# Transformer stack with differential attention, latent attention, and modulated mixer layers

A Trainium2 kernel in Tile, and a series of changes to it. Each change is traced through the code, then its result is given.

The kernel runs a stack of layers on a 1024 by 1024 activation: differential attention in `layer0`, latent attention in `layer1`, then mixer and feed-forward parts. Products on TensorE use operands split into a high and a low F32R part, three matmuls for each pair in `mm3`, and PSUM results are evacuated by ScalarE and VectorE. Work is written as Python generators: `merge` alternates one head's attention with fill work, namely the projections for that head and the next and the steps of `modulation`, which builds scale, shift and gate columns. SBUF tiles come from tagged pools with fixed slot counts (`SBUF_TAGS`), PSUM tiles from the tags `s`, `m` and `f`. Data dependencies are turned into semaphore waits automatically, and a tile whose tag is full waits until an earlier tile of that tag has had its last access.

## The inputs

The reference program's inputs, by name, type and shape:

~~~text
x: float32 [1, 1024, 1024]
c: float32 [1, 1024]
positions: int32 [1, 1024]
ada_w0: float32 [1024, 3072]
ada_b0: float32 [3072]
norm_g0: float32 [1024]
w_in0: float32 [1024, 4096]
lam_q1: float32 [64]
lam_k1: float32 [64]
lam_q2: float32 [64]
lam_k2: float32 [64]
subln_g: float32 [128]
w_out0: float32 [1024, 1024]
ada_w1: float32 [1024, 3072]
ada_b1: float32 [3072]
norm_g1: float32 [1024]
w_in1: float32 [1024, 1728]
q_a_norm_g: float32 [384]
w_q_b: float32 [384, 1536]
kv_a_norm_g: float32 [256]
w_kv_b: float32 [256, 2048]
w_out1: float32 [1024, 1024]
final_norm_g: float32 [1024]
c_2: float32 [1, 1024]
positions_2: int32 [1, 1024]
w_ada_2: float32 [1, 1024, 6144]
b_ada_2: float32 [1, 6144]
g_mix_2: float32 [1, 1024]
w_in_2: float32 [1, 1024, 2816]
g_sgu_2: float32 [1, 256]
w_sp_2: float32 [1, 4, 128, 128]
b_sp_2: float32 [1, 4, 128]
w_out_2: float32 [1, 1024, 1024]
g_ffn_2: float32 [1, 1024]
w_up_2: float32 [1, 1024, 5632]
conv_w_2: float32 [1, 3, 5632]
conv_b_2: float32 [1, 5632]
w_down_2: float32 [1, 2816, 1024]
g_final_2: float32 [1024]
~~~

## The kernel

This version passes the check below. Parts that the changes do not touch are left out, as marked.

~~~python
import math
from contextlib import ExitStack
from itertools import chain
import concourse.bass as bass
import concourse.tile as tile
from concourse import mybir
from concourse.masks import make_identity
F32 = mybir.dt.float32
F32R = mybir.dt.float32r
I32 = mybir.dt.int32
AF = mybir.ActivationFunctionType
ALU = mybir.AluOpType
AX = mybir.AxisListType.X
PSUM = bass.MemoryType.PSUM
DRAM = bass.MemoryType.DRAM
S = 1024
D = 1024
EPS = 1e-6
BIG = 1e30
ZMAX = 41.0
HP_A = HP_M = HP_C = HP_B = 0
LEAD = 0
ROPE_INV = [10000.0 ** (-i / 32.0) for i in range(32)]
SBUF_TAGS = {
    "h4": (4096, 16),
    "kk": (4096, 4),
    "qq": (4096, 4),
    "ab": (4096, 2),
    "pt": (8192, 4),
    "e": (4096, 3),
    "v": (8192, 1),
    "z": (4096, 2),
    "wr": (2048, 2),
    "wh": (4096, 2),
    "wl": (4096, 2),
    "tb": (4096, 2),
    "t2": (2048, 3),
    "tf": (2048, 3),
}
def alternate(a, b):
    for _ in a:
        next(b, None)
        yield
    yield from b
def drain(g):
    for _ in g:
        pass
def ahead(tc, gen, offset):
    if not offset:
        yield from gen
        return
    while True:
        with tc.high_priority(offset):
            x = next(gen, drain)
        if x is drain:
            return
        yield x
def some(g, n):
    for _ in range(n):
        if next(g, drain) is drain:
            return
        yield
def merge(main, fill):
    for _ in range(LEAD):
        next(fill, None)
    for _ in main:
        next(fill, None)
    drain(fill)
def pace(main, total, early, fill, n):
    w = done = 0
    for x in main:
        w += x or 1
        if next(early, 0) == 0:
            while done < n * w / total:
                next(fill, None)
                done += 1
    drain(early)
    drain(fill)
class Net:
    def __init__(self, ctx, tc, a, stop=None):
        self.tc, self.nc, self.a, self.stop = tc, tc.nc, a, stop
        self.pools = {
            t: ctx.enter_context(tc.tile_pool(name=f"p_{t}", bufs=n)) for t, (_, n) in SBUF_TAGS.items()
        }
        self.cst = ctx.enter_context(tc.tile_pool(name="cst", bufs=1))
        self.sm = ctx.enter_context(tc.tile_pool(name="sm", bufs=4))
        self.ps_s = ctx.enter_context(tc.tile_pool(name="ps_s", bufs=2, space=PSUM))
        self.ps_m = ctx.enter_context(tc.tile_pool(name="ps_m", bufs=2, space=PSUM))
        self.dr = ctx.enter_context(tc.tile_pool(name="dr", bufs=1, space=DRAM))
        self.n = 0
        self.mod = {}
    def t(self, tag, shape, dt=F32):
        self.n += 1
        return self.pools[tag].tile(shape, dt, tag=tag, name=f"{tag}_{self.n}")
    def pm(self, shape=(128, 512), tag="m"):
        self.n += 1
        return self.ps_m.tile(list(shape), F32, tag=tag, name=f"{tag}_{self.n}")
    def pS(self, shape=(128, 1024)):
        self.n += 1
        return self.ps_s.tile(list(shape), F32, tag="s", name=f"s_{self.n}")
    def c(self, shape, name, dt=F32):
        return self.cst.tile(shape, dt, tag=name, name=name)
    def small(self, cols, tag):
        self.n += 1
        bufs = {"nm": 3, "sum": 4, "lse": 2, "ld": 1, "al": 2, "ss": 1}[tag]
        return self.sm.tile([128, cols], F32, tag=tag, name=f"{tag}_{self.n}", bufs=bufs)
    def scratch(self, shape, name):
        return self.dr.tile(shape, F32, tag=name, name=name)
    def lo(self, lo, src, hi, eng=None):
        (eng or self.nc.vector).tensor_sub(lo, src, hi.bitcast(F32))
    def wblock(self, src, k, m, lo_eng=None):
        return self.wload([src], k, m, lo_eng)
    def wload(self, srcs, k, m, lo_eng=None):
# ... lines 114 to 117 left out
        for k0 in range(0, k, step):
            n = min(step, k - k0)
            raw = self.t("wr", [128, n, m])
            for i, src in enumerate(srcs):
                nc.sync.dma_start(
                    raw[:, :, i * mm:(i + 1) * mm],
                    src[k0 * 128:(k0 + n) * 128].rearrange("(k p) m -> p k m", p=128))
            h = hi[:, k0:k0 + n]
            nc.scalar.copy(h, raw)
            self.lo(lo[:, k0:k0 + n], raw, h, lo_eng or nc.gpsimd)
        return [(hi[:, i], lo[:, i]) for i in range(k)]
    def mm3(self, out, ws, rs, start=True, stop=True):
        n, last = 0, 3 * len(ws) - 1
        for (wh, wl), (rh, rl) in zip(ws, rs):
            for l, r in ((wh, rh), (wh, rl), (wl, rh)):
                self.nc.tensor.matmul(out, l, r, start=start and n == 0, stop=stop and n == last)
                n += 1
    def setup(self):
        nc, a = self.nc, self.a
        eye = self.t("t2", [128, 128])
        make_identity(nc, eye)
        self.ident_r = self.c([128, 128], "ident_r", F32R)
        nc.scalar.copy(self.ident_r, eye)
        self.ident = self.ident_r.bitcast(F32)
        self.ones1 = self.c([128, 1], "ones_f")
        nc.vector.memset(self.ones1, 1.0)
        self.ones_r = self.c([128, 128], "ones_r", F32R)
        nc.vector.tensor_copy(self.ones_r, self.ones1.to_broadcast([128, 128]))
        self.eps = self.c([128, 1], "eps")
        nc.vector.memset(self.eps, EPS)
        self.halfpi = self.c([128, 1], "halfpi")
        nc.vector.memset(self.halfpi, math.pi / 2)
        self.inv = self.c([128, 1], "inv4")
        self.col = {}
    def columns(self, tile_name, width, names):
        nc, a = self.nc, self.a
        rows = self.t("t2", [128, 128])
        off = 0
        where = {}
        for nme in names:
            if nme.startswith("conv_w"):
                ap = a["conv_w_2"][0, int(nme[-1])]
            else:
                ap = a[nme]
                if len(ap.shape) == 2:
                    ap = ap[0]
            ap = ap.rearrange("(j p) -> j p", p=128)
            j = ap.shape[0]
            nc.sync.dma_start(rows[off:off + j], ap)
            where[nme] = (off, j)
            off += j
        ps = self.pm((128, 128))
        nc.tensor.transpose(ps[:, 0:off], rows[0:off], self.ident[0:off, 0:off])
        cols = self.c([128, width], tile_name)
        nc.vector.tensor_copy(cols[:, 0:off], ps[:, 0:off])
        for nme, (o, j) in where.items():
            self.col[nme] = cols[:, o:o + j]
    def mask_tile(self, name, op, pattern, mult):
        nc = self.nc
        m = self.t("t2", [128, 128])
        nc.gpsimd.memset(m, 0.0)
        nc.gpsimd.affine_select(m, m, pattern, op, -BIG, base=0, channel_multiplier=mult)
        out = self.c([128, 128], name, F32R)
        nc.scalar.copy(out, m)
        return out
    def rope_tables(self, nme):
        nc, a = self.nc, self.a
        inv = self.inv
        two_pi = 2 * math.pi
        c1 = 6.28125
        r1 = two_pi - c1
        c2 = float(int(r1 * 2 ** 20)) / 2 ** 20
        c3 = two_pi - c1 - c2
        magic = 12582912.0
        lim = 3.1415925
        pi = self.t("e", [128, S], I32)
        nc.sync.dma_start(pi, a[nme].to_broadcast([128, S]))
        ang = self.t("e", [128, S])
        nc.vector.tensor_copy(ang, pi)
        nc.vector.tensor_scalar_mul(ang, ang, inv[:, 0:1])
        k = pi.bitcast(F32)
        nc.vector.tensor_scalar_mul(k, ang, 1.0 / two_pi)
        nc.vector.tensor_scalar_add(k, k, magic)
        nc.vector.tensor_scalar_sub(k, k, magic)
        for cc in (c1, c2, c3):
            nc.vector.scalar_tensor_tensor(ang, k, -cc, ang, ALU.mult, ALU.add)
        nc.vector.tensor_scalar(ang, ang, lim, -lim, ALU.min, ALU.max)
        cos, sin = self.t("tb", [128, S]), self.t("tb", [128, S])
        nc.scalar.activation(k, ang, AF.Abs)
        nc.scalar.activation(cos, k, AF.Sin, bias=self.halfpi, scale=-1.0)
        nc.scalar.activation(sin, ang, AF.Sin)
        self.tabs = (cos, sin)
        self.tc.keep_in_program_order(nc.scalar.preload_act_table_set("natural_log_exp_and_others"))
    def sigmoid(self, sg, z, src):
        nc = self.nc
        nc.scalar.activation(sg, src, AF.Abs)
        nc.scalar.activation(sg, sg, AF.Exp, scale=-1.0)
        nc.scalar.activation(sg, sg, AF.Ln, bias=1.0)
        nc.vector.scalar_tensor_tensor(sg, z, 0.0, sg, ALU.min, ALU.subtract)
        nc.scalar.activation(sg, sg, AF.Exp)
    def silu_small(self, src, n, name):
        nc = self.nc
        out = self.c([128, n], name)
        t = self.small(n, "ss")
        self.sigmoid(t, src, src)
        nc.vector.tensor_mul(out, src, t)
        return out
    def modulation(self, cs, w, bcol, names, acc_tag="t2", w_tag="wr", width=512):
        nc = self.nc
        for g, nme in names:
            out = self.c([128, 8], nme)
            self.mod[nme] = out
            for c0 in range(0, 1024, width):
                acc = self.t(acc_tag, [128, width])
                for k in range(8):
                    wt = self.t(w_tag, [128, width])
                    nc.sync.dma_start(wt, w[k * 128:(k + 1) * 128, g * 1024 + c0:g * 1024 + c0 + width])
                    if k == 0:
                        nc.vector.tensor_scalar_mul(acc, wt, cs[:, 0:1])
                    else:
                        nc.vector.scalar_tensor_tensor(acc, wt, cs[:, k:k + 1], acc, ALU.mult, ALU.add)
                    if k in (1, 3, 5):
                        yield
                for i in range(0, width, 512):
                    ps = self.pm((128, 4, 128))
                    for j in range(4):
                        nc.tensor.transpose(ps[:, j], acc[:, i + j * 128:i + (j + 1) * 128], self.ident)
                    o = (c0 + i) // 128
                    nc.vector.reduce_sum(out[:, o:o + 4], ps, axis=AX)
                if c0 + width == 1024:
                    nc.vector.tensor_add(out, out, bcol[:, g * 8:(g + 1) * 8])
                yield
    def scale_col(self, g, scale, name):
        out = self.c([128, g.shape[1]], name)
        self.nc.vector.scalar_tensor_tensor(out, scale, 1.0, g, ALU.add, ALU.mult)
        return out
    def stat_acc(self, acc, x, gcol=None, first=False, eng=None):
        nc = self.nc
        if first:
            nc.scalar.activation(acc, x, AF.Square, scale=1.0 if gcol is None else gcol)
            return
        sq = self.t("tf", [128, 512])
        nc.scalar.activation(sq, x, AF.Square, scale=1.0 if gcol is None else gcol)
        (eng or nc.gpsimd).tensor_add(acc, acc, sq)
    def stat_sum(self, acc):
        nc = self.nc
        hi = self.t("t2", [128, 512], F32R)
        nc.scalar.copy(hi, acc)
        lo = self.t("tf", [128, 512], F32R)
        self.lo(lo, acc, hi)
        ps = self.pm()
        nc.tensor.matmul(ps, self.ones_r, hi, start=True, stop=False)
        nc.tensor.matmul(ps, self.ones_r, lo, start=False, stop=True)
        return ps
    def rsqrt_mean(self, out, sums, dim):
        nc = self.nc
        nc.scalar.activation(out, sums, AF.Ln, scale=1.0 / dim, bias=self.eps)
        nc.scalar.activation(out, out, AF.Exp, scale=-0.5)
        return out
    def stat_end(self, acc, dim):
        return self.rsqrt_mean(acc, self.stat_sum(acc), dim)
    def new_xt(self, tags):
        n = 8 // len(tags)
        tiles = [self.t(tag, [128, n, 512]) for tag in tags]
        return tiles, [t[:, i] for t in tiles for i in range(n)]
    def move_xt(self, xs, half, tiles, store):
        n = 8 // len(tiles)
        for g, t in enumerate(tiles):
            ap = xs[g * n * 128:(g + 1) * n * 128, half * 512:(half + 1) * 512].rearrange("(c p) t -> p c t", p=128)
            if store:
                self.nc.sync.dma_start(ap, t)
            else:
                self.nc.sync.dma_start(t, ap)
    def make_h(self, xt, rr, acol, bcol, scaled=None):
        nc = self.nc
        out = []
        for c in range(8):
            if scaled is None:
                t = self.t("tf", [128, 512])
                nc.vector.scalar_tensor_tensor(t, xt[c], acol[:, c:c + 1], rr, ALU.mult, ALU.mult)
            else:
                t = scaled[c]
            h = self.t("h4", [128, 2, 512], F32R)
            nc.scalar.activation(h[:, 0], t, AF.Identity, bias=bcol[:, c:c + 1])
            nc.vector.scalar_tensor_tensor(h[:, 1], t, bcol[:, c:c + 1], h[:, 0].bitcast(F32), ALU.add, ALU.subtract)
            out.append((h[:, 0], h[:, 1]))
        return out
    def load_x(self):
        nc, a = self.nc, self.a
        toks = []
        for i in range(8):
            tk = self.t(("kk", "qq")[i // 4], [128, 1024])
            nc.sync.dma_start(tk, a["x"][0, i * 128:(i + 1) * 128, :])
            toks.append(tk)
            if i == 0:
                nc.sync.dma_start(self.inv, a["inv4"])
                self.columns("cols_a", 88, ["c", "ada_b0", "norm_g0", "subln_g", "norm_g1", "ada_b1", "q_a_norm_g",
                                            "kv_a_norm_g", "c_2"])
        return toks
    def turn_x(self, toks, half):
        nc = self.nc
        tiles, xt = self.new_xt(("pt", "pt"))
        for c in range(8):
            ps = self.pm((128, 4, 128), "mf"[c % 2])
            for i in range(4):
                nc.tensor.transpose(ps[:, i], toks[half * 4 + i][:, c * 128:(c + 1) * 128], self.ident)
            nc.scalar.copy(xt[c], ps.rearrange("p a b -> p (a b)"))
        acc = self.t("t2", [128, 512])
        for c in range(8):
            self.stat_acc(acc, xt[c], first=c == 0)
        return tiles, xt, self.stat_end(acc, D)
    def proj(self, ws, hts, half, rows=128):
        ps = self.pm(tag="f")
        self.mm3(ps[0:rows], ws, hts[half])
        return ps
# ... lines 333 to 403 left out
    def move(self, dst, src):
        self.nc.sync.dma_start(dst.bitcast(F32), src.bitcast(F32))
    def score(self, ps, q, j, kk, ks, stop=True):
        nc = self.nc
        nc.tensor.matmul(ps, q(0, j), kk[:, ks], start=True, stop=False)
        nc.tensor.matmul(ps, q(1, j), kk[:, ks], start=False, stop=stop)
# ... lines 410 to 455 left out
    def exp_row(self, ps, scale):
        nc = self.nc
        nm = self.small(1, "nm")
        nc.vector.reduce_max(nm, ps, axis=AX, negate=True)
        nc.vector.tensor_scalar_mul(nm, nm, scale)
        e = self.t("e", [128, S])
        sm = self.small(1, "sum")
        nc.scalar.activation(e, ps, AF.Exp, bias=nm, scale=scale, accum_out=sm)
        nc.vector.reciprocal(sm, sm)
        return e, sm
    def pt_new(self, n=4):
        return [self.t("pt", [128, 4, 512], F32R) for _ in range(n)]
    def pt_fill(self, pts, p, slot, ktiles):
        nc = self.nc
        qs = slice(slot * 128, slot * 128 + 128)
        for g in range((ktiles + 3) // 4):
            n = min(4, ktiles - 4 * g)
            ps = self.pm((128, 4, 128))
            for i in range(n):
                kt = 4 * g + i
                nc.tensor.transpose(ps[:, i], p[:, kt * 128:(kt + 1) * 128], self.ident)
            hi, lo = pts[2 * g][:, 0:n, qs], pts[2 * g + 1][:, 0:n, qs]
            nc.scalar.copy(hi, ps[:, 0:n])
            self.lo(lo, ps[:, 0:n], hi)
    def pv(self, v, pts):
        ps = self.pm()
        self.mm3(ps, [(v[:, 0, k], v[:, 1, k]) for k in range(8)],
                 [(pts[2 * (k // 4)][:, k % 4], pts[2 * (k // 4) + 1][:, k % 4]) for k in range(8)])
        return ps
    def out_proj(self, w, ots, gcol, xs_in, xs_out, half, tags, stats, accs, box):
# ... lines 486 to 489 left out
        for n in range(8):
            ws = self.wblock(w[:, n * 128:(n + 1) * 128], 8, 128)
            ps = self.pm(tag="f")
            self.mm3(ps, ws, ots)
            nc.vector.scalar_tensor_tensor(xt[n], ps, gcol[:, n:n + 1], xt[n], ALU.mult, ALU.add)
            for acc, gc in zip(accs, stats):
                self.stat_acc(acc, xt[n], None if gc is None else gc[:, n:n + 1], first=n == 0, eng=nc.vector)
            yield
        if xs_out is not None:
            self.move_xt(xs_out, half, tiles, True)
    def keep_o(self, o):
        t = self.t("h4", [128, 2, 512], F32R)
        self.nc.scalar.copy(t[:, 0], o)
        self.lo(t[:, 1], o, t[:, 0])
        return t[:, 0], t[:, 1]
    def put_o(self, o, od, c, half, ots):
        if ots is None:
            self.nc.sync.dma_start(od[c, :, half * 512:half * 512 + 512], o)
        else:
            ots[half][c] = self.keep_o(o)
    def load_o(self, od, half, cs, ots, fac=None):
        nc = self.nc
        sl = slice(half * 512, half * 512 + 512)
        for c in cs:
            raw = self.t("wr", [128, 512])
            nc.sync.dma_start(raw, od[c, :, sl])
            if fac is not None and c >= 5:
                fc = self.t("wr", [128, 512])
                g = c - 5
                for e in range(2):
                    nc.sync.dma_start(
                        fc[64 * e:64 * e + 64], fac[2 * g + e:2 * g + e + 1, sl].to_broadcast([64, 512]))
                nc.vector.tensor_mul(raw, raw, fc)
            ots[c] = self.keep_o(raw)
            if c % 2:
                yield
    def last_head(self, att, w0, w1, early, loads, proj):
        w = done = 0
        for x in att:
            w += x or 1
            if w <= w0:
                if next(early, drain) is drain:
                    next(loads, None)
                    next(loads, None)
            else:
                drain(early)
                drain(loads)
                while done * w1 < 8 * (w - w0):
                    next(proj, None)
                    done += 1
        drain(proj)
    def da_attention(self, h, kk, q, box, od, ots=None):
        nc = self.nc
        def end(o, half):
            nc.vector.tensor_mul(o, o, box[1][:, half * 512:half * 512 + 512])
            self.put_o(o, od, h, half, ots)
        for half in range(2):
            pts = self.pt_new()
            for slot in range(4):
                es = []
                for s in range(2):
                    ps = self.pS()
                    for kh in range(2):
                        ks = slice(kh * 512, kh * 512 + 512)
                        self.score(ps[:, ks], q[s], half * 4 + slot, kk[s], ks)
                    es.append(self.exp_row(ps, 0.125))
                (e0, r0), (e1, r1) = es
                nc.gpsimd.tensor_scalar(e1, e1, r1, self.neglam, ALU.mult, ALU.mult)
                nc.vector.scalar_tensor_tensor(e0, e0, r0, e1, ALU.mult, ALU.add)
                self.pt_fill(pts, e0, slot, 8)
                yield
            if half and ots is None:
                end(o, 0)
            ps = self.pv(box[0], pts)
            acc = self.t("t2", [128, 512])
            self.stat_acc(acc, ps, first=True)
            o = self.t("t2", [128, 512])
            nc.scalar.activation(o, ps, AF.Copy, scale=self.subg)
            rr = self.stat_end(acc, 128)
            nc.vector.tensor_mul(o, o, rr)
            if half or ots is not None:
                end(o, half)
    def lambdas(self):
        nc, a = self.nc, self.a
        lam = []
        for i in (1, 2):
            ta, tb = self.t("t2", [128, 64]), self.t("t2", [128, 64])
            nc.sync.dma_start(ta, a[f"lam_q{i}"].rearrange("(o n) -> o n", o=1).to_broadcast([128, 64]))
            nc.sync.dma_start(tb, a[f"lam_k{i}"].rearrange("(o n) -> o n", o=1).to_broadcast([128, 64]))
            nc.vector.tensor_mul(ta, ta, tb)
            l = self.c([128, 1], f"lam{i}")
            nc.vector.reduce_sum(l, ta, axis=AX)
            nc.scalar.activation(l, l, AF.Exp)
            lam.append(l)
        lam_init = 0.8 - 0.6 * math.exp(0.0)
        self.neglam = self.c([128, 1], "neglam")
        nc.vector.tensor_sub(self.neglam, lam[1], lam[0])
        nc.vector.tensor_scalar_add(self.neglam, self.neglam, -lam_init)
        self.subg = self.c([128, 1], "subg")
        nc.vector.tensor_scalar_mul(self.subg, self.col["subln_g"], 1.0 - lam_init)
    def layer0(self):
        nc, a = self.nc, self.a
        toks = self.load_x()
        cs = self.silu_small(self.col["c"], 8, "c_act")
        self.rope_tables("positions")
        mods = lambda *names: self.modulation(cs, a["ada_w0"], self.col["ada_b0"], names, "e", "h4", 1024)
        tiles0, xt0, rr0 = self.turn_x(toks, 0)
        tiles1, xt1, rr1 = self.turn_x(toks, 1)
        drain(mods((1, "scale0")))
        acol = self.scale_col(self.col["norm_g0"], self.mod["scale0"], "acol0")
        space = [self.t("z", [128, 2, 512]), self.t("z", [128, 2, 512]), self.t("v", [128, 4, 512])]
        scaled = [t[:, i] for t in space for i in range(t.shape[1])]
        for c in range(8):
            nc.vector.scalar_tensor_tensor(scaled[c], xt0[c], acol[:, c:c + 1], rr0, ALU.mult, ALU.mult)
        drain(mods((0, "shift0")))
        shift = self.mod["shift0"]
        hts = [self.make_h(xt0, rr0, acol, shift, scaled), self.make_h(xt1, rr1, acol, shift)]
        xs0 = self.scratch([D, S], "xs0")
        for half, tiles in enumerate((tiles0, tiles1)):
            self.move_xt(xs0, half, tiles, True)
        if self.stop == "h0":
            return self.dump_h(hts)
        od = self.scratch([8, 128, S], "od0")
        w = a["w_in0"]
        def qk(h, box):
            box.append((yield from self.qk_rope(w, h * 128, 1024 + h * 128, hts)))
        def v(h, box):
            box.append((yield from self.v_tiles(w, 2048 + h * 128, 8, hts)))
        def z(h, box):
            yield from self.silu_block(w, 3072 + h * 128, hts, box)
        box = []
        drain(qk(0, box))
        self.lambdas()
        self.columns("cols_b", 56, ["b_ada_2", "final_norm_g"])
        self.columns("cols_c", 62, ["g_mix_2", "g_ffn_2", "g_sgu_2", "conv_b_2"])
        late = chain(
            self.modulation(cs, a["ada_w0"], self.col["ada_b0"], [(2, "gate0")]),
            self.modulation(cs, a["ada_w1"], self.col["ada_b1"], [(1, "scale1"), (0, "shift1"), (2, "gate1")]))
        for h in range(7):
            (kq,), box, b2 = box, [], []
            fill = alternate(chain(v(h, b2), qk(h + 1, box), z(h, b2)), some(late, 4 if h else 8))
            merge(ahead(self.tc, self.da_attention(h, *kq, b2, od), HP_A), fill)
        drain(late)
        (kq,), b2 = box, []
        self.xs1 = self.scratch([D, S], "xs1")
        ots = [[None] * 8, [None] * 8]
        acc = self.t("z", [128, 2, 512])
        xbox = [[], []]
        proj = [
            self.out_proj(a["w_out0"], ots[half], self.mod["gate0"], xs0, self.xs1, half, tags, [None], [acc[:, half]],
                          xbox[half])
            for half, tags in enumerate((("kk", "kk", "ab", "ab"), ("pt", "pt")))]
        self.last_head(
            self.da_attention(7, *kq, b2, od, ots), 4, 4, chain(v(7, b2), z(7, b2)),
            self.load_o(od, 0, range(7), ots[0]), proj[0])
        drain(self.load_o(od, 1, range(7), ots[1]))
        acol = self.scale_col(self.col["norm_g1"], self.mod["scale1"], "acol1")
        res = []
        for half in range(2):
            drain(proj[half])
            res.append(self.make_h(xbox[half][1], self.stat_end(acc[:, half], D), acol, self.mod["shift1"]))
        return res
    def lora_norm(self, w, c0, n, dim, gcol, hts, tags):
        nc = self.nc
        accs = [self.t("t2", [128, 512]) for _ in range(2)]
        raws = []
        for b in range(n):
            ws = self.wblock(w[:, c0 + b * 128:c0 + (b + 1) * 128], 8, 128)
            raw = self.t("e", [128, S])
            for half in range(2):
                ps = self.proj(ws, hts, half)
                r = raw[:, half * 512:half * 512 + 512]
                nc.vector.tensor_copy(r, ps)
                self.stat_acc(accs[half], r, first=b == 0)
            raws.append(raw)
        rrs = [self.stat_end(acc, dim) for acc in accs]
        out = [[], []]
        for b in range(n):
            for half in range(2):
                x = self.t("tf", [128, 512])
                nc.vector.scalar_tensor_tensor(
                    x, raws[b][:, half * 512:half * 512 + 512], gcol[:, b:b + 1], rrs[half], ALU.mult, ALU.mult)
                t = self.t(tags[(2 * b + half) % len(tags)], [128, 2, 512], F32R)
                nc.scalar.copy(t[:, 0], x)
                self.lo(t[:, 1], x, t[:, 0])
                out[half].append((t[:, 0], t[:, 1]))
        return out
    def mla_kpe(self, w, c0, hts, kd):
        nc = self.nc
        ws = self.wload([w[:, c0:c0 + 64]] * 2, 8, 128)
        kpe = self.t("e", [128, S], F32R)
        for half in range(2):
            sl = slice(half * 512, half * 512 + 512)
            ps = self.proj(ws, hts, half)
            t = self.t("tf", [128, 512])
            nc.scalar.copy(t, ps)
            sw = self.t("tf", [128, 512])
            for r in range(4):
                o = r ^ 1
# ... lines 689 to 722 left out
    def split_psum(self, ps, dst):
        self.nc.scalar.copy(dst[:, 0], ps)
        self.lo(dst[:, 1], ps, dst[:, 0])
    def mla_head(self, h, wq, wkv, qa, ckv, qpe, box):
        nc = self.nc
        ws = self.wblock(wq[:, h * 192:h * 192 + 128], 3, 128)
        qn = []
        for half in range(2):
            t = self.t("h4", [128, 2, 512], F32R)
            self.split_psum(self.proj(ws, qa, half), t)
            qn.append(t)
            yield
        qp = []
        for hl in range(2):
            t = self.t("h4", [128, S], F32R)
            nc.sync.dma_start(t.bitcast(F32), qpe[h, hl:hl + 1].to_broadcast([2, 64, S]))
            qp.append(t)
        ws = self.wblock(wkv[:, h * 256:h * 256 + 128], 2, 128)
        kn = []
        for half in range(2):
            t = self.t("h4", [128, 2, 512], F32R)
            self.split_psum(self.proj(ws, ckv, half), t)
            kn.append(t)
            yield
        box += [qn, qp, kn]
    def mla_v(self, h, wkv, ckv, box):
        box.append((yield from self.v_tiles(wkv, h * 256 + 128, 2, ckv)))
    def mla_attention(self, h, qn, qp, kn, vbox, kpe, zd, od, ots=None):
        nc = self.nc
        scale = 192.0 ** -0.5
        for half in range(2):
            pts = self.pt_new()
            z = self.t("t2", [128, 512])
            nc.sync.dma_start(z, zd[h, :, half * 512:half * 512 + 512])
            for slot in range(4):
                qi = half * 4 + slot
                ql = slice(slot * 128, slot * 128 + 128)
                qs = slice(qi * 128, qi * 128 + 128)
                ps = self.pS()
                for kh in range(2):
                    ks = slice(kh * 512, kh * 512 + 512)
                    o = ps[:, ks]
                    q, k = qn[half], kn[kh]
                    nc.tensor.matmul(o, q[:, 0, ql], k[:, 0], start=True, stop=False)
                    nc.tensor.matmul(o, q[:, 0, ql], k[:, 1], start=False, stop=False)
                    nc.tensor.matmul(o, q[:, 1, ql], k[:, 0], start=False, stop=False)
                    nc.tensor.matmul(o, qp[0][:, qs], kpe[:, ks], start=False, stop=False)
                    nc.tensor.matmul(o, qp[1][:, qs], kpe[:, ks], start=False, stop=True)
                e, r = self.exp_row(ps, scale)
                nc.gpsimd.tensor_scalar(e, e, r, 1.0, ALU.mult, ALU.mult)
                self.pt_fill(pts, e, slot, 8)
                yield
            ps = self.pv(vbox[0], pts)
            o = self.t("t2", [128, 512])
            nc.vector.tensor_mul(o, ps, z)
            self.put_o(o, od, h, half, ots)
    def layer1(self, hts):
# ... lines 780 to 785 left out
        def zp():
            for h in range(8):
                box = []
                yield from self.silu_block(w, 704 + h * 128, hts, box)
                nc.sync.dma_start(zd[h], box[0])
        zg = zp()
        kd = self.scratch([128, S], "kd")
        qa = self.lora_norm(w, 0, 3, 384, self.col["q_a_norm_g"], hts, ("kk", "kk", "ab"))
        ckv = self.lora_norm(w, 384, 2, 256, self.col["kv_a_norm_g"], hts, ("qq",))
        qpe = self.scratch([8, 2, 64, S], "qpe")
        for g in (self.mla_kpe(w, 640, hts, kd), self.mla_qpe(a["w_q_b"], qa, qpe)):
            for _ in g:
                next(zg)
                next(zg)
        drain(zg)
        kpe = self.t("h4", [128, S], F32R)
        nc.sync.dma_start(kpe.bitcast(F32), kd)
        od = self.scratch([8, 128, S], "od1")
        cs2 = self.silu_small(self.col["c_2"], 8, "c2_act")
        mods = self.modulation(
            cs2, a["w_ada_2"][0], self.col["b_ada_2"],
            [(1, "scale_m"), (0, "shift_m"), (2, "gate_m"), (4, "scale_f"), (3, "shift_f"), (5, "gate_f")])
        def head(h, box):
            return self.mla_head(h, a["w_q_b"], a["w_kv_b"], qa, ckv, qpe, box)
        box = []
        drain(head(0, box))
        for h in range(7):
            cur, box, vbox = box, [], []
            fill = alternate(chain(self.mla_v(h, a["w_kv_b"], ckv, vbox), head(h + 1, box)), some(mods, 8))
            merge(ahead(self.tc, self.mla_attention(h, *cur, vbox, kpe, zd, od), HP_M), fill)
        drain(mods)
        m2 = self.mod
        for nme in ("gate_m", "gate_f"):
            nc.vector.tensor_scalar_add(m2[nme], m2[nme], 1.0)
        fg = self.col["final_norm_g"]
        acol = self.scale_col(self.col["g_mix_2"], m2["scale_m"], "acol2")
        acol_f = self.c([128, 8], "acol2f")
        nc.vector.tensor_mul(acol_f, acol, fg)
        self.xs2 = self.scratch([D, S], "xs2")
        cur, vbox = box, []
        ots = [[None] * 8, [None] * 8]
        accs = [self.t("z", [128, 2, 512]) for _ in range(2)]
        xbox = [[], []]
        proj = [
            self.out_proj(a["w_out1"], ots[half], m2["gate1"], self.xs1, None, half, tags, [None, fg],
                          [accs[half][:, 0], accs[half][:, 1]], xbox[half])
            for half, tags in enumerate((("kk",) * 4, ("pt", "pt")))]
        self.last_head(
            self.mla_attention(7, *cur, vbox, kpe, zd, od, ots), 4, 4, self.mla_v(7, a["w_kv_b"], ckv, vbox),
            self.load_o(od, 0, range(7), ots[0]), proj[0])
        drain(self.load_o(od, 1, range(7), ots[1]))
        hts = []
        for half in range(2):
            drain(proj[half])
            tiles, xt = xbox[half]
            acc, accg = accs[half][:, 0], accs[half][:, 1]
            sums, sums_g = self.stat_sum(acc), self.stat_sum(accg)
            rr = self.rsqrt_mean(acc, sums, D)
            rr2 = self.t("tf", [128, 512])
            nc.vector.tensor_mul(rr2, rr, rr)
            nc.vector.tensor_mul(accg, sums_g, rr2)
            rf = self.rsqrt_mean(accg, accg, D)
            nc.vector.tensor_mul(rf, rf, rr)
            hts.append(self.make_h(xt, rf, acol_f, m2["shift_m"]))
            for c in range(8):
                nc.vector.scalar_tensor_tensor(xt[c], xt[c], fg[:, c:c + 1], rr, ALU.mult, ALU.mult)
            self.move_xt(self.xs2, half, tiles, True)
            if half == 0:
                self.rope_tables("positions_2")
        return hts
    def plain_block(self, w, c0, hts):
        ws = self.wblock(w[:, c0:c0 + 128], 8, 128)
        for half in range(2):
            yield self.proj(ws, hts, half)
    def gelu(self, ps, dst):
        nc = self.nc
        c1 = 2.0 * math.sqrt(2.0 / math.pi)
        nc.scalar.copy(dst, ps)
        t = self.t("tf", [128, 512])
        nc.scalar.activation(t, ps, AF.Square)
        nc.vector.tensor_scalar(t, t, 0.044715 * c1, c1, ALU.mult, ALU.add)
        nc.vector.tensor_mul(t, t, dst)
        sg = self.t("tf", [128, 512])
        self.sigmoid(sg, t, t)
        nc.gpsimd.tensor_mul(dst, dst, sg)
# ... lines 871 to 952 left out
    def mixer_v(self, w, cols, hts, perm, box):
        box.append((yield from self.v_tiles(w, cols, 8, hts, perm=perm, pair=True)))
    def fold(self, ps, y, e):
        nc = self.nc
        a0, b0 = 64 * e, 64 * (1 - e)
        t = self.t("t2", [128, 512])
        nc.scalar.copy(t[a0:a0 + 64], ps[b0:b0 + 64])
        yv = y[a0:a0 + 64]
        tv, pv = t[a0:a0 + 64], ps[a0:a0 + 64]
        if len(yv.shape) == 3:
            tv, pv = (x.rearrange("p (r i) -> p r i", r=yv.shape[1]) for x in (tv, pv))
        nc.vector.tensor_add(yv, pv, tv)
    def mixer_b_attention(self, p, kk, q, vbox, od, ots=None):
        nc = self.nc
        for half in range(2):
# ... lines 968 to 1005 left out
    def mixer_c_qk(self, w, g, d, hts, box):
        box += yield from self.qk_rope(w, 1664 + g * 128, 2048 + g * 128, hts, perm=d)
    def mixer_c_attention(self, g, d, kk, q, vbox, lse, od):
        nc = self.nc
        y = self.t("z", [128, S])
# ... lines 1011 to 1108 left out
    def mixers(self, hts):
# ... lines 1110 to 1114 left out
        dil = (1, 4, 16)
        def qk(i, box):
            return self.mixer_c_qk(w, i, dil[i], hts, box) if i < 3 else self.mixer_b_qk(w, i - 3, hts, box)
        vcol = lambda i: 2432 + i * 128 if i < 3 else 1280 + (i - 3) * 128
# ... lines 1119 to 1160 left out
    def conv(self, ps, j):
        nc = self.nc
        col = lambda i: self.col[f"conv_w{i}"][:, j:j + 1]
        t = self.t("e", [128, S])
        nc.scalar.activation(t, ps, AF.Identity, scale=col(2), bias=self.col["conv_b_2"][:, j:j + 1])
        for i, sh in ((1, 1), (0, 2)):
            nc.vector.scalar_tensor_tensor(t[:, sh:], ps[:, 0:S - sh], col(i), t[:, sh:], ALU.mult, ALU.add)
        return t
# ... lines 1169 to 1246 left out
    def dump_h(self, hts):
        nc = self.nc
        for half in range(2):
            for c in range(8):
                t = self.t("t2", [128, 512])
                nc.vector.tensor_add(t, hts[half][c][0].bitcast(F32), hts[half][c][1].bitcast(F32))
                nc.sync.dma_start(self.a["out"][0, c * 128:(c + 1) * 128, half * 512:half * 512 + 512], t)
    def dump_x(self, xs):
        self.nc.sync.dma_start(self.a["out"][0], xs)
# ... lines 1256 to 1278 left out
def body(tc, a, stop=None):
    with ExitStack() as ctx:
        Net(ctx, tc, a, stop).run()
_INS = [
# ... lines 1283 to 1287 left out
def kernel(**inputs):
# ... lines 1289 to 1294 left out
    given["inv4"] = np.tile(np.array(ROPE_INV, np.float32), 4).reshape(128, 1)
    for n, v in given.items():
        arrays[f"in_{n}_dram"] = v
        aps[n] = nc.dram_tensor(f"in_{n}_dram", v.shape, mybir.dt.from_np(v.dtype), kind="ExternalInput").ap()
    aps["out"] = nc.dram_tensor("out_0_dram", (1, S, D), F32, kind="ExternalOutput").ap()
# ... lines 1300 to 1304 left out
~~~

## The check

Each version is built for the chip and then run in the instruction-level simulator with its race detector on. The run must end, and the outputs must be finite and agree with the reference within bounds. A version can fail by a data race (a PSUM bank conflict among them), a semaphore race, a deadlock, NaN or inf, wrong values, a read of memory that it has not written, or a refusal by the build. The simulator fills memory that was never written with NaN and refuses most reads of bytes that still belong to an earlier tile. Tile gives a tile its slot at its first write; tiles of one tag take their slots in the order in which the code first writes them, while other ready work may be reordered; a deadlock over slots is found when the kernel is built.

## Change 1, to the kernel above

~~~diff
--- before.py
+++ after.py
@@ -236,7 +236,7 @@
                         nc.vector.tensor_scalar_mul(acc, wt, cs[:, 0:1])
                     else:
                         nc.vector.scalar_tensor_tensor(acc, wt, cs[:, k:k + 1], acc, ALU.mult, ALU.add)
-                    if k in (1, 3, 5):
+                    if k % 2:
                         yield
                 for i in range(0, width, 512):
                     ps = self.pm((128, 4, 128))
~~~

The `yield` in `modulation` now comes after every odd `k`, so each column block takes five steps instead of four, while the step counts passed to `some` stay the same. Two things are to be checked: whether the three `t2` slots suffice when `acc` is still open as `da_attention` reaches `stat_end`, and whether `drain(late)` and `drain(mods)` finish every column before it is read.

`merge` calls `next(fill, None)` once per `yield` of `da_attention`, and `alternate` takes one step of `late` each time. After the four slots of head 0's first half, `late` has made four steps. They stop at `k` = 1, 3, 5 and 7, so `acc` holds all eight products but its transposes belong to the fifth step.

`da_attention` then writes its own `acc` and `o`, both `t2`. With the modulation's `acc`, all three slots are held, and `stat_sum` asks for a fourth, `hi`. The statistics `acc` is still read by the copy into `hi`, and `o` by the multiply with `rr` after `stat_end`. The modulation's `acc` is freed by transposes into a `m` tile that stands behind `stat_sum`'s `ps = self.pm()` in that tag. That `ps` is first written by a matmul reading `hi`. The circle is closed.

The drains would suffice: `late` has 40 steps, 32 in the loop and 8 drained; `mods` has 60, 56 and 4. The slots stop the build.

Verdict: it deadlocks.

Result: the version deadlocked.

~~~text
DeadlockException: Deadlock detected!
Tile wr_286_1397 (needed by I-1398, InstDMACopy from kernel.py::122) is waiting for a slot of tag 'wr' of pool 'p_wr' (bufs=2); all of that tag's slots are held by wr_272_1349, wr_273_1352.
Tile t2_233_1164 (needed by I-1165, InstTensorCopy from kernel.py::265) is waiting for a slot of tag 't2' of pool 'p_t2' (bufs=3); all of that tag's slots are held by t2_168_838, t2_231_1160, t2_232_1162.
Tile e_280_1375 (needed by I-1377, InstActivation from kernel.py::463) is waiting for a slot of tag 'e' of pool 'p_e' (bufs=3); all of that tag's slots are held by e_242_1186, e_254_1257, e_276_1363.
Tile s_297_1457 (needed by I-1458, InstMatmult from kernel.py::408) is waiting for a slot of tag 's' of pool 'ps_s' (bufs=2); all of that tag's slots are held by s_278_1367, s_293_1445.
[cut]
~~~

## Change 2, to the kernel above

~~~diff
--- before.py
+++ after.py
@@ -627,7 +627,7 @@
             self.modulation(cs, a["ada_w1"], self.col["ada_b1"], [(1, "scale1"), (0, "shift1"), (2, "gate1")]))
         for h in range(7):
             (kq,), box, b2 = box, [], []
-            fill = alternate(chain(v(h, b2), qk(h + 1, box), z(h, b2)), some(late, 4 if h else 8))
+            fill = alternate(chain(v(h, b2), qk(h + 1, box), z(h, b2)), some(late, 5))
             merge(ahead(self.tc, self.da_attention(h, *kq, b2, od), HP_A), fill)
         drain(late)
         (kq,), b2 = box, []
~~~

Each of the seven heads in `layer0`'s loop now takes up to five steps of `late`, instead of eight in the first and four in the others. Two things are to be checked: whether all of `late`'s columns are complete before their first reader, and whether an `acc` left open between steps lets `da_attention` and `stat_sum` get their `t2` slots and `m` tiles in code order.

`late` covers four columns of two blocks, and a block takes four steps, three at `k in (1, 3, 5)` and one after its transposes: 32 steps. Seven heads offer 35, so the last column ends inside head 6 and `drain(late)` has nothing left. The columns are complete before `self.mod["gate0"]` is read.

In head 0 the first half takes four steps and closes the first block. The fifth step, after the first slot of the second half, writes the second block's `acc` with `k` 0 and 1, and `some` is then spent. That `acc` goes on only in head 1's fill. At the end of the second half, `end(o, 0)` gives back the old `o`; then `acc` and the new `o` take the other two `t2` slots, and `stat_sum` needs a third for `hi`.

`acc` and `o` are both read after `hi` is written. The modulation's `acc` waits for its transposes, whose `m` tile stands behind `stat_sum`'s `ps` in that tag. That `ps` is first written by a matmul on `hi`, so the three slots never free.

Verdict: it deadlocks.

Result: the version deadlocked.

~~~text
DeadlockException: Deadlock detected!
Tile wh_362_1786 (needed by I-1791, InstTensorCopy from kernel.py::363) is waiting for a slot of tag 'wh' of pool 'p_wh' (bufs=2); all of that tag's slots are held by wh_323_1599, wh_358_1770.
Tile wr_369_1829 (needed by I-1830, InstDMACopy from kernel.py::234) is waiting for a slot of tag 'wr' of pool 'p_wr' (bufs=2); all of that tag's slots are held by wr_364_1788, wr_365_1795.
Tile t2_306_1543 (needed by I-1544, InstTensorCopy from kernel.py::265) is waiting for a slot of tag 't2' of pool 'p_t2' (bufs=3); all of that tag's slots are held by t2_252_1249, t2_304_1539, t2_305_1541.
Tile e_354_1750 (needed by I-1752, InstActivation from kernel.py::463) is waiting for a slot of tag 'e' of pool 'p_e' (bufs=3); all of that tag's slots are held by e_315_1567, e_335_1658, e_350_1738.
[cut]
~~~

## Change 3, to the kernel above

~~~diff
--- before.py
+++ after.py
@@ -236,7 +236,7 @@
                         nc.vector.tensor_scalar_mul(acc, wt, cs[:, 0:1])
                     else:
                         nc.vector.scalar_tensor_tensor(acc, wt, cs[:, k:k + 1], acc, ALU.mult, ALU.add)
-                    if k in (1, 3, 5):
+                    if k % 2:
                         yield
                 for i in range(0, width, 512):
                     ps = self.pm((128, 4, 128))
@@ -627,7 +627,7 @@
             self.modulation(cs, a["ada_w1"], self.col["ada_b1"], [(1, "scale1"), (0, "shift1"), (2, "gate1")]))
         for h in range(7):
             (kq,), box, b2 = box, [], []
-            fill = alternate(chain(v(h, b2), qk(h + 1, box), z(h, b2)), some(late, 4 if h else 8))
+            fill = alternate(chain(v(h, b2), qk(h + 1, box), z(h, b2)), some(late, 5))
             merge(ahead(self.tc, self.da_attention(h, *kq, b2, od), HP_A), fill)
         drain(late)
         (kq,), b2 = box, []
@@ -811,7 +811,7 @@
         drain(head(0, box))
         for h in range(7):
             cur, box, vbox = box, [], []
-            fill = alternate(chain(self.mla_v(h, a["w_kv_b"], ckv, vbox), head(h + 1, box)), some(mods, 8))
+            fill = alternate(chain(self.mla_v(h, a["w_kv_b"], ckv, vbox), head(h + 1, box)), some(mods, 7))
             merge(ahead(self.tc, self.mla_attention(h, *cur, vbox, kpe, zd, od), HP_M), fill)
         drain(mods)
         m2 = self.mod
~~~

`modulation` now yields after every odd `k`, and the heads take up to five steps of `late` in `layer0` and seven of `mods` in `layer1`. Two things are to be checked: whether `acc`, still open when `da_attention` ends its first half, leaves enough `t2` slots for `stat_end`, and whether `drain(late)` and `drain(mods)` complete the remaining columns before they are read.

A block of `modulation` now has five steps: `k` = 1, 3, 5, 7, and one that issues the transposes and `reduce_sum`. A head's allowance of five matches one block, but `da_attention` ends its first half after four slots, hence after four calls of `next(fill, None)`. In head 0 the first block's `acc` is then fully summed and not yet transposed.

The first half continues with `acc` and `o` in `t2`, so the tag's three slots are taken, and `stat_end` reaches `hi = self.t("t2", [128, 512], F32R)`. `acc` is needed for the copy into `hi`, and `o` for the multiply by `rr`. The remaining holder is freed by its transposes. They write a `m` tile that must follow `stat_sum`'s `ps` in tag order, and the first matmul into that `ps` reads `hi`. `hi` waits for the transposes, the transposes for `ps`, and `ps` for `hi`: a deadlock.

The drains are in order. `late` has 40 steps, 35 in the loop and 5 drained; `mods` has 60, 49 in the loop and 11 drained, each before its readers.

Verdict: it deadlocks.

Result: the version deadlocked.

~~~text
DeadlockException: Deadlock detected!
Tile t2_233_1164 (needed by I-1165, InstTensorCopy from kernel.py::265) is waiting for a slot of tag 't2' of pool 'p_t2' (bufs=3); all of that tag's slots are held by t2_168_838, t2_231_1160, t2_232_1162.
Tile f_286_1399 (needed by I-1400, InstMatmult from kernel.py::133) is waiting for a slot of tag 'f' of pool 'ps_m' (bufs=2); all of that tag's slots are held by f_250_1218, f_262_1289.
Tile e_277_1368 (needed by I-1370, InstActivation from kernel.py::463) is waiting for a slot of tag 'e' of pool 'p_e' (bufs=3); all of that tag's slots are held by e_242_1186, e_254_1257, e_273_1356.
Tile s_292_1444 (needed by I-1445, InstMatmult from kernel.py::408) is waiting for a slot of tag 's' of pool 'ps_s' (bufs=2); all of that tag's slots are held by s_275_1360, s_288_1432.
[cut]
~~~

## Change 4, to the kernel above

~~~diff
--- before.py
+++ after.py
@@ -811,7 +811,7 @@
         drain(head(0, box))
         for h in range(7):
             cur, box, vbox = box, [], []
-            fill = alternate(chain(self.mla_v(h, a["w_kv_b"], ckv, vbox), head(h + 1, box)), some(mods, 8))
+            fill = alternate(chain(self.mla_v(h, a["w_kv_b"], ckv, vbox), head(h + 1, box)), some(mods, 7))
             merge(ahead(self.tc, self.mla_attention(h, *cur, vbox, kpe, zd, od), HP_M), fill)
         drain(mods)
         m2 = self.mod
~~~

Each of the seven heads in `layer1`'s loop now takes up to seven steps of `mods` instead of eight. Two things are to be checked: whether the three `t2` slots can serve `z` and `o` of `mla_attention` while a `modulation` `acc` stays open across a head boundary, and whether all six columns are complete before `scale_col` and the `gate_m` and `gate_f` updates read them.

A block of `modulation` takes four steps, so after heads 0 to 5, at steps 7, 14, 21, 28, 35 and 42, the current block stands 3, 2, 1, 0, 3 and 2 steps in. One `acc` may thus stay open, never two: the next block's `acc` is written in the step after the transposes of the last. At the end of a half `mla_attention` holds `z` and `o`, which with `acc` makes three `t2` slots.

`nc.vector.tensor_mul(o, ps, z)` needs only the `pv` result and `z`, and the store in `put_o` only `o`. There is no `stat_end` here, hence no `hi`, and once `o` has the third slot, which an earlier `o` or a transposed `acc` gave back, neither `z` nor `o` needs a later `t2` or `m` tile to be released. The next half's `z` takes a slot that they give back, and the open `acc` goes on in the fill that follows.

Six columns of two blocks make 48 steps, and seven heads offer 49. Six heads take 42 and the last takes the remaining 6, ending with the final `tensor_add`. `scale_col` and the updates of `gate_m` and `gate_f` follow `drain(mods)`.

Verdict: it passes the check.

Result: the version passed the check.

## Change 5, on top of change 4

~~~diff
--- before.py
+++ after.py
@@ -145,6 +145,7 @@
         nc.vector.tensor_copy(self.ones_r, self.ones1.to_broadcast([128, 128]))
         self.eps = self.c([128, 1], "eps")
         nc.vector.memset(self.eps, EPS)
+        self.tc.keep_in_program_order(nc.scalar.preload_act_table_set("natural_log_exp_and_others"))
         self.halfpi = self.c([128, 1], "halfpi")
         nc.vector.memset(self.halfpi, math.pi / 2)
         self.inv = self.c([128, 1], "inv4")
@@ -236,7 +237,7 @@
                         nc.vector.tensor_scalar_mul(acc, wt, cs[:, 0:1])
                     else:
                         nc.vector.scalar_tensor_tensor(acc, wt, cs[:, k:k + 1], acc, ALU.mult, ALU.add)
-                    if k in (1, 3, 5):
+                    if k % 2:
                         yield
                 for i in range(0, width, 512):
                     ps = self.pm((128, 4, 128))
@@ -244,9 +245,7 @@
                         nc.tensor.transpose(ps[:, j], acc[:, i + j * 128:i + (j + 1) * 128], self.ident)
                     o = (c0 + i) // 128
                     nc.vector.reduce_sum(out[:, o:o + 4], ps, axis=AX)
-                if c0 + width == 1024:
-                    nc.vector.tensor_add(out, out, bcol[:, g * 8:(g + 1) * 8])
-                yield
+            nc.vector.tensor_add(out, out, bcol[:, g * 8:(g + 1) * 8])
     def scale_col(self, g, scale, name):
         out = self.c([128, g.shape[1]], name)
         self.nc.vector.scalar_tensor_tensor(out, scale, 1.0, g, ALU.add, ALU.mult)
@@ -627,7 +626,7 @@
             self.modulation(cs, a["ada_w1"], self.col["ada_b1"], [(1, "scale1"), (0, "shift1"), (2, "gate1")]))
         for h in range(7):
             (kq,), box, b2 = box, [], []
-            fill = alternate(chain(v(h, b2), qk(h + 1, box), z(h, b2)), some(late, 4 if h else 8))
+            fill = alternate(chain(v(h, b2), qk(h + 1, box), z(h, b2)), some(late, 5))
             merge(ahead(self.tc, self.da_attention(h, *kq, b2, od), HP_A), fill)
         drain(late)
         (kq,), b2 = box, []
~~~

`setup` gains a table preload, `layer0` takes up to five steps of `late` per head, and `modulation`'s end-of-block yield moves to `k == 7`, ahead of the transposes. Two things are to be checked: whether an `acc` awaiting its transposes leaves `stat_end` in `da_attention` a `t2` slot, and whether the last block's `reduce_sum` and `tensor_add` are issued before the column is read.

`modulation` now stops only at `k` = 1, 3, 5 and 7; a block's transposes run when the generator is next resumed. In head 0, `alternate` resumes `late` once per attention slot. After the four slots of the first half it rests at `k == 7`, and `acc` keeps its `t2` slot with its transposes unissued.

`da_attention` goes on to `pv`, writes its own `acc` and `o` in the other two slots, and calls `stat_end`. `hi` in `stat_sum` finds no slot. The statistics `acc` must be copied into `hi`, and `o` waits for `rr`, which comes from that sum. The modulation's `acc` waits for its transposes. Their `m` tile is behind `stat_sum`'s `ps` in that tag, and `ps` gets its first write from a matmul on `hi`. Every holder waits for `hi`, so the slots are deadlocked.

The tail holds: `late` yields 32 times, and one more resumption runs the last `reduce_sum` and `tensor_add`; seven heads allow 35. `mods` yields 48 times and is allowed 49. Both tails precede their readers.

Verdict: it deadlocks.

Result: the version deadlocked.

~~~text
DeadlockException: Deadlock detected!
Tile wr_286_1398 (needed by I-1399, InstDMACopy from kernel.py::122) is waiting for a slot of tag 'wr' of pool 'p_wr' (bufs=2); all of that tag's slots are held by wr_253_1251, wr_254_1254.
Tile t2_233_1165 (needed by I-1166, InstTensorCopy from kernel.py::264) is waiting for a slot of tag 't2' of pool 'p_t2' (bufs=3); all of that tag's slots are held by t2_168_839, t2_231_1161, t2_232_1163.
Tile e_280_1376 (needed by I-1378, InstActivation from kernel.py::462) is waiting for a slot of tag 'e' of pool 'p_e' (bufs=3); all of that tag's slots are held by e_242_1187, e_257_1265, e_276_1364.
Tile s_295_1452 (needed by I-1453, InstMatmult from kernel.py::407) is waiting for a slot of tag 's' of pool 'ps_s' (bufs=2); all of that tag's slots are held by s_278_1368, s_291_1440.
[cut]
~~~
